# A change to a kernel

A Trainium2 kernel in raw Bass. Each change is traced through the code before it is run; then its result is given, and at the end why.

## The inputs

From the reference program:

~~~python
D_MODEL = 1024
BATCH = 1
SEQ = 256
DEPTH = 2
RET_HEADS = 4
RET_DK = 128
RET_DV = 128
FOX_HEADS = 8
FOX_DH = 64
D_FF = 2816
CHUNK = 128
Q_BLOCK = 128
ROPE_BASE = 10000.0
EPS = 1e-6
RET_QK = RET_HEADS * RET_DK
RET_V = RET_HEADS * RET_DV
FOX_W = FOX_HEADS * FOX_DH
IN_SPLITS = (RET_QK, RET_QK, RET_V, RET_V, FOX_W, FOX_W, FOX_W, FOX_HEADS, D_MODEL, D_MODEL)
IN_COLS = sum(IN_SPLITS)
GRID_W = 64
CTX_LEN = 256
HEAD_DIM = 64
A_Q_HEADS = 16
A_KV_HEADS = 4
A_GROUP = A_Q_HEADS // A_KV_HEADS
WINDOW = 128
BLOCK = 128
B_HEADS = D_MODEL // (2 * HEAD_DIM)
N_EXPERTS = 16
N_GROUPS = 4
GROUP_SIZE = N_EXPERTS // N_GROUPS
TOP_K = 2
GROUP_SCORE_K = 2
D_EXPERT = D_MODEL // 2
ROPE_THETA = 10000.0
N_A_LAYERS = (DEPTH + 1) // 2
N_B_LAYERS = DEPTH // 2
DEEPNORM_ALPHA = (2 * DEPTH) ** 0.25
DEEPNORM_BETA = (8 * DEPTH) ** -0.25
LN_EPS = 1e-6
SUBLN_EPS = 1e-5
NEG_INF = -1e30
ATTN_SCALE = HEAD_DIM ** -0.5
F32 = jnp.float32
_drawn_inputs = setup_inputs
def setup_inputs(seed=0):
    out = dict(first_inputs(seed))
    for name, value in second_inputs(seed + 1).items():
        if name != "x":
            out[name + "_2"] = value
    return out
def setup_inputs(seed=0):
    import zlib
    import numpy as np
    out = dict(_drawn_inputs(seed))
    spreads = {}
    factors = {'norm_ffn1': 3.225,
     'ret_norm': 16.758,
     'norm_ffn2': 3.668,
     'b_ada_2': 3.131,
     'sink_a_2': 56.348,
     'lambda_b_2': 6.026,
     'subln_b_2': 124.097,
     'b_forget': 3.361,
     'norm_final': 3.169}
    for name, (base, spread) in spreads.items():
        noise = np.random.default_rng([zlib.crc32(name.encode()), seed]).standard_normal(out[name].shape)
        drawn = base * np.exp(spread * noise) if base else spread * noise
        out[name] = __import__('jax').numpy.asarray(drawn.astype(out[name].dtype))
    for name, factor in factors.items():
        out[name] = (out[name] * factor).astype(out[name].dtype)
    return out
~~~

## The kernel

This version passes the check below. Parts that the changes do not touch are left out, as marked.

~~~python
from contextlib import ExitStack
import numpy as np
import concourse.bass as bass
from concourse import mybir
P = 128
D = 1024
FF = 2816
NE = 16
DE = 512
ALU = mybir.AluOpType
ACT = mybir.ActivationFunctionType
F32 = mybir.dt.float32
# ... lines 13 to 59 left out
    def up(self, event=None, by=1):
        self.n += by
        if event is not None:
            self.also(event)
        return self.handle, by
    def also(self, event):
        assert event not in self.seen, event
        self.seen[event] = self.n
    def at(self, event):
        return self.handle, (1 if self.known is None else self.known[event])
    def last(self):
        return self.handle, self.n
# ... lines 72 to 74 left out
    def wait_ge(self, handle, value):
        if self.met.get(id(handle), 0) < value:
            self.met[id(handle)] = value
            self.e.wait_ge(handle, value)
class Banks:
    def __init__(self, ids):
        self.ids, self.i = ids, 0
    def take(self):
        self.i += 1
        return self.ids[(self.i - 1) % len(self.ids)]
NRAW = 4
SUB = 1024
NSPLIT = 5
# ... lines 88 to 94 left out
def build(nc, A, out, consts, decay, known):
    with ExitStack() as ctx:
# ... lines 97 to 109 left out
        HB = sb("HB", [P, 2, D])
        GB = sb("GB", [P, 2, D])
        SC = sb("SC", [P, 13700])
# ... lines 113 to 118 left out
        PS = [ctx.enter_context(nc.psum_tensor(f"PS{i}", [P, 512], F32)) for i in range(8)]
# ... lines 120 to 129 left out
        x_in, mod_out, gain_in, hd_out, yd_out, yd_end, xg_in, yf_in, yg_in = ([count(f"{n}{i}") for i in range(2)] for n in (
            "x_landed", "mod_stored", "gain_landed", "hd_stored", "yd_stored", "yd_last_stored", "xg_landed",
            "first_results_landed", "second_results_landed"))
        more_pe, more_act, more_dve, more_gate, more_up, more_down, more_xg, more_yd = (count(f"more_{n}") for n in (
            "pe_done", "act_done", "dve_done", "gate_landed", "up_landed", "down_landed", "xg_landed", "yd_stored"))
        C, at = {}, 0
# ... lines 136 to 146 left out
        sink, subln, rbias, lamb, crow = small(16), small(128), small(16), small(256), small(128)
        stat = small(512)
# ... lines 149 to 158 left out
        rs = [stat[:, t:t + 1] for t in range(2)]
# ... lines 160 to 167 left out
        def heads(t, n):
            return t.rearrange("p (h d) -> p h d", h=n)
        def tile(x, t):
            return x[:, :, t * P:(t + 1) * P]
        def half_of(t, v):
            return t[:, 512 * v:512 * v + 512]
        bank = {}
        freed = [[] for _ in range(8)]
        chunks, parts, of = [], [], {}
# ... lines 177 to 179 left out
        def plan(name, w, k0, nk, c0, ncol, gain, whole=False):
            n, ks, mine = len(chunks), max(1, SUB // ncol), []
            chunks.append((w, k0, nk, c0, ncol, gain))
            for k in range(0, nk, ks):
                mine.append(len(parts))
                if whole:
                    whole_parts.add(len(parts))
                else:
                    splits.append(len(parts))
                parts.append((n, k, min(ks, nk - k)))
            span.append((mine[0], mine[-1]))
            of.setdefault(name, []).extend(mine)
            return mine
        def chunk_ap(n):
            w, k0, nk, c0, ncol, _ = chunks[n]
# ... lines 195 to 206 left out
        def halves_at(m):
            n, _, nk = parts[m]
# ... lines 209 to 221 left out
        def chunk_cuts(m):
            n, k, nk = parts[m]
            w, k0, _, _, ncol, gain = chunks[n]
# ... lines 225 to 233 left out
        def hi_parts(e, q, m, most=NSPLIT):
            for _ in range(min(most, until(m) - split_hi[0])):
                i = split_hi[0]
                j = splits[i]
                split_hi[0] += 1
                n = parts[j][0]
                q.wait_ge(raw_in[n % NRAW].handle, 16 * (n // NRAW + 1))
                if i >= NSPLIT:
                    q.wait_ge(*pe.at(f"used {splits[i - NSPLIT]}"))
                for c, g in chunk_cuts(j):
                    e.activation(HI[:, i % NSPLIT, c], raw_of(j)[:, c], ACT.Copy,
                                 scale=1.0 if g is None else g).then_inc(*hi_done.up())
                hi_done.also(j)
        def lo_parts(e, q, m, most=NSPLIT):
            for _ in range(min(most, until_low(m) - split_lo[0])):
                i = split_lo[0]
                j = splits[i]
                split_lo[0] += 1
                q.wait_ge(*hi_done.at(j))
                for c, g in chunk_cuts(j):
                    hi = HI[:, i % NSPLIT, c].bitcast(F32)
                    if g is None:
                        e.tensor_tensor(LO[:, i % NSPLIT, c], raw_of(j)[:, c], hi, ALU.subtract).then_inc(*lo_done.up())
                    else:
                        e.scalar_tensor_tensor(LO[:, i % NSPLIT, c], raw_of(j)[:, c], g, hi, ALU.mult,
                                               ALU.subtract).then_inc(*lo_done.up())
                lo_done.also(j)
        def load_chunks(e, q, m, end=None):
            while sent[0] < len(chunks):
                n = sent[0]
                if n == end:
                    return
                if any(b <= first_part(n) and b > m for b in edge):
                    return
                if n >= NRAW:
                    j = last_part(n - NRAW)
                    if j in whole_parts:
                        if j >= m:
                            return
                        q.wait_ge(*pe.at(f"used {j}"))
                    else:
                        if turn_of(j) >= until_low(m):
                            return
                        q.wait_ge(*lo_done.at(j))
                sent[0] += 1
                _, _, nk, _, ncol, _ = chunks[n]
                raw = RAW[:, n % NRAW, 0:nk * ncol].rearrange("p (k c) -> p k c", k=nk)
                e.dma_start(raw, chunk_ap(n)).then_inc(*raw_in[n % NRAW].up(by=16))
# ... lines 282 to 291 left out
        def pe_gemm(e, q, name, w, k0, nk, c0, ncol, xh, xl, tiles, banks, first, last, gain=None):
            for m in plan(name, w, k0, nk, c0, ncol, gain):
                _, k, kk = parts[m]
# ... lines 295 to 340 left out
        def pe_turn(e, q, name, srcs, rot):
            b = pe_bank(q, name, rot)
            pe_free(q, b)
            for k, s in enumerate(srcs):
                x = e.matmul(PS[b][:, k * P:k * P + P], s, ident, start=True, stop=True, is_transpose=True)
            x.then_inc(*pe.up(name))
            return b
        def blocks(src, n=4, at=0):
            return [src[:, (at + k) * P:(at + k + 1) * P] for k in range(n)]
        def every(src, n, at=0):
            x = src.rearrange("p (q k) -> p k q", k=n)
            return [x[:, at + k, :] for k in range(4)]
        def turned(name, m=4):
            return PS[bank[name]][:, 0:m * P].rearrange("p (k c) -> p k c", k=m)
# ... lines 355 to 433 left out
                e.tensor_tensor(rs[t], rs[t], C["half"].to_broadcast([P, 1]), ALU.pow).then_inc(
                    *pool.up(f"{s} rs {t}"))
# ... lines 436 to 473 left out
        def pe_ffn_out(e, q, s, w_out, j):
# ... lines 475 to 481 left out
            for k0 in range(0, pc // P, 2):
                for m in plan(f"{s} out {j}", w_out, c0 // P + k0, 2, 0, D, None):
# ... lines 484 to 487 left out
                    for t in range(2):
                        a, b = tile(gh, t)[:, k, :], tile(gl, t)[:, k, :]
                        for h in range(2):
# ... lines 491 to 493 left out
                            hh, ll = half_of(hi[:, 0, :], h), half_of(lo[:, 0, :], h)
# ... lines 495 to 499 left out
        def pe_ffn_end(e, q, s, w_out, c0, gh, gl):
            mine = plan(f"{s} out 5", w_out, c0 // P, 2, 0, D, None)
            for t in range(2):
                for m in mine:
# ... lines 504 to 506 left out
                    for h in range(2):
                        o, hh, ll = PS[4 + 2 * t + h][:, :], half_of(hi[:, 0, :], h), half_of(lo[:, 0, :], h)
# ... lines 509 to 619 left out
        side = {(0, 0): 0, (0, 1): 1, (0, 2): 0, (1, 0): 0, (1, 1): 0, (1, 2): 1}
        def pe_ada(e, q, s, groups):
            for l, g in groups:
                b = 5
                for k in range(8):
                    for m in plan(f"ada {l}{g}{k}", ("w_ada_2", l), k, 1, 2048 * g, 2048, None, whole=True):
                        n = parts[m][0]
                        q.wait_ge(raw_in[n % NRAW].handle, 16 * (n // NRAW + 1))
                        q.wait_ge(*dve.at("c silu"))
                        if k == 0:
                            pe_free(q, b)
                        for j in range(4):
                            x = e.matmul(PS[b][32 * j:32 * j + 32, :], CS[:, k, :], RAW[:, n % NRAW, 512 * j:512 * j + 512],
                                         start=k == 0, stop=k == 7)
                        x.then_inc(*pe.up(f"used {m}"))
                    yield
                pe.also(f"ada {l}{g}")
                freed[b] = [(dve, f"mod {l}{g}")]
        def act_ada(e, q, s, groups, stage, stage_free):
            for i, (l, g) in enumerate(groups):
                v = side[l, g]
                if i < 2:
                    for ev in stage_free(v):
                        q.wait_ge(*ev)
                else:
                    q.wait_ge(*mod_out[v].last())
                for r in range(2):
                    e.dma_start(stage[v][r:P:32, :], A["b_ada_2"][l, 2048 * g:2048 * g + 2048].rearrange(
                        "(j c) -> j c", j=4)).then_inc(*bias_in[v].up(by=16))
                bias_in[v].also(f"bias {l}{g}")
                for k in range(8):
                    if s not in SPLIT_FROM:
                        hi_parts(e, q, of[f"ada {l}{g}{k}"][0])
                    yield
                q.wait_ge(*dve.at(f"mod {l}{g}"))
                for r in range(2):
                    e.dma_start(MOD[l, r, 2048 * g:2048 * g + 2048].rearrange("(j c) -> j c", j=4),
                                stage[v][r:P:32, :]).then_inc(*mod_out[v].up(by=16))
                mod_out[v].also(f"mod {l}{g}")
        def dve_ada(e, q, s, groups, stage):
            for l, g in groups:
                v = side[l, g]
                for k in range(8):
                    if s not in SPLIT_FROM:
                        lo_parts(e, q, of[f"ada {l}{g}{k}"][0])
                    yield
                q.wait_ge(*pe.at(f"ada {l}{g}"))
                q.wait_ge(*bias_in[v].at(f"bias {l}{g}"))
                e.tensor_tensor(stage[v], PS[5][:, :], stage[v], ALU.add).then_inc(*dve.up(f"mod {l}{g}"))
        def sp_ada(e, q, s, groups):
            for l, g in groups:
                for k in range(8):
                    for m in of[f"ada {l}{g}{k}"]:
                        load_chunks(e, q, m)
        M_FILL = [[(0, 0), (0, 1)], [(0, 2)]]
# ... lines 675 to 693 left out
        def pe_mix(e, q, l):
            s, w, gain = f"mix{l}", ("w_in", l), 2 + l
            rot = Banks([0, 1, 2, 3, 6, 7])
            fill = pe_ada(e, q, s, M_FILL[l])
# ... lines 698 to 869 left out
        def act_mix(e, q, l):
            s = f"mix{l}"
            fill = act_ada(e, q, s, M_FILL[l], m_stage, lambda t: [act.at(f"{s} sq {t}")])
# ... lines 873 to 976 left out
        def dve_mix(e, q, l):
            s = f"mix{l}"
            fill = dve_ada(e, q, s, M_FILL[l], m_stage)
# ... lines 980 to 1030 left out
            def decay_spread(t):
                z, _, e2 = (m_lf[:, 24 * t + 8 * i:24 * t + 8 * i + 8] for i in range(3))
# ... lines 1033 to 1056 left out
            def ret_norm(t):
                ss = stat[:, 16 + 4 * t:20 + 4 * t]
                sq = HB[:, t, 512:1024]
# ... lines 1060 to 1066 left out
            def ret_gate(t):
                ss = stat[:, 16 + 4 * t:20 + 4 * t]
# ... lines 1069 to 1148 left out
        def pool_mix(e, q, l):
# ... lines 1150 to 1162 left out
            for t in range(2):
                ss = stat[:, 16 + 4 * t:20 + 4 * t]
                q.wait_ge(*dve.at(f"{s} ret ms {t}"))
                e.tensor_tensor(ss, ss, C["half"].to_broadcast([P, 4]), ALU.pow).then_inc(*pool.up(f"{s} ret rs {t}"))
# ... lines 1167 to 1210 left out
        def dve_last_norm(e, q):
# ... lines 1212 to 1215 left out
            for t in range(2):
                q.wait_ge(*pool.at(f"last rs {t}"))
                e.scalar_tensor_tensor(HB[:, t, :], XL[:, t, :], rs[t], h_sc[0], ALU.mult, ALU.mult).then_inc(*dve.up())
                q.wait_ge(*dve.last())
                e.tensor_tensor(HB[:, t, :], HB[:, t, :], h_sh[0], ALU.add).then_inc(*dve.up(f"qa hid {t}"))
        def dve_last_x(e, q):
            for t in range(2):
                e.scalar_tensor_tensor(XL[:, t, :], XL[:, t, :], rs[t], GB[:, 0, :], ALU.mult, ALU.mult).then_inc(
# ... lines 1224 to 1229 left out
        def dve_small(e, q):
            q.wait_ge(*act.at("lambda exp"))
            e.tensor_tensor(neglam, l2[:, 1:2], l2[:, 0:1], ALU.subtract).then_inc(*dve.up())
            q.wait_ge(*dve.last())
            e.tensor_scalar(neglam, neglam, -LAM_INIT, None, ALU.add).then_inc(*dve.up())
            e.tensor_scalar(negsink, sink, -1.0, None, ALU.mult).then_inc(*dve.up())
            e.tensor_scalar(subln, subln, 1.0 - LAM_INIT, None, ALU.mult).then_inc(*dve.up("small"))
        def pool_last_norm(e, q):
            for t in range(2):
                q.wait_ge(*dve.at(f"last ms {t}"))
                e.tensor_tensor(rs[t], rs[t], C["half"].to_broadcast([P, 1]), ALU.pow).then_inc(
                    *pool.up(f"last rs {t}"))
# ... lines 1242 to 1245 left out
        def dve_modulate_ctx(e, q, s, dsts):
            q.wait_ge(*ctx_in.at("ctx"))
            q.wait_ge(*hid_in[1].at("hid rows 1"))
# ... lines 1249 to 1305 left out
            e.tensor_tensor(mv(g, 1), mv(g, 1), C["half"].to_broadcast([P, 1]), ALU.pow).then_inc(
                *pool.up(f"{s} rstd {g}"))
        def dve_norms(e, q, s, gain, tiles):
            for g in tiles:
# ... lines 1310 to 1316 left out
                e.scalar_tensor_tensor(x, x, mv(g, 1), GB[:, 0, :], ALU.mult, ALU.add).then_inc(
                    *dve.up(f"{s} x {g}"))
        def dve_rope(e, q, src, nh, t, ta, tb, event):
# ... lines 1320 to 1325 left out
            for half in range(2):
                e.tensor_tensor(b5[:, :, :, half, :], src5[:, :, :, 1 - half, :],
                                s4[:, :, half, :].unsqueeze(1).to_broadcast([P, nh, 2, 16]), ALU.mult).then_inc(
# ... lines 1329 to 1341 stand in the diff
            return x.rearrange("p (n v d) -> p n v d", n=4, v=2)
        def a_keys(t):
            return range(4) if t < 2 else range(2, 4)
        def pe_out_T(e, q, s, t, ready, rot):
            q.wait_ge(*dve.at(f"{s} {ready}"))
            for h in range(2):
                b = pe_turn(e, q, f"{s} oT {t}{h}", blocks(HBS[t % 2], 4, 4 * h), rot)
                freed[b] = [(dve, f"{s} oT {t}{h} lo")]
# ... lines 1350 to 1355 stand in the diff
                    pe_hidden_T(e, q, s, (2, 3), HBS, rot2)
# ... lines 1357 to 1363 left out
            for blk in A_BLOCKS:
# ... lines 1365 to 1373 left out
                if last is not None:
                    turn_tok(last)
                last = blk
            turn_tok(last)
# ... lines 1378 to 1384 stand in the diff
                    for u in pair:
                        pe_free(q, pe_bank(q, f"{s} qk {u}", rot3))
# ... lines 1387 to 1394 left out
                    for u in pair:
                        b = bank[f"{s} qk {u}"]
                        if t < 2:
# ... lines 1398 to 1427 stand in the diff
            act_hidden_T(e, q, s, (0, 1, 2, 3))
            def turn_in(blk):
                for t in range(4):
                    dst = a_k4 if blk == 2 else a_q4[:, 4 * blk:4 * blk + 4, :]
                    q.wait_ge(*pe.at(f"{s} tT {blk}{t}"))
                    e.activation(dst[:, :, t * P:t * P + P], turned(f"{s} tT {blk}{t}"),
                                 ACT.Copy, scale=1.0 if blk == 2 else 0.125).then_inc(*act.up(f"{s} tT in {blk}{t}"))
            last = None
            for blk in A_BLOCKS:
# ... lines 1437 to 1440 left out
                for t in range(4):
                    src = PS[bank[f"{s} p{blk} {t}"]][:, :]
                    q.wait_ge(*pe.at(f"{s} p{blk} {t}"))
                    if t >= 2:
                        if last is not None:
                            q.wait_ge(*pe.at(f"{s} tT {last}{t}"))
                        if blk == 2:
                            e.activation(doubled(a_tok[t]), twice(src[:, 0:256]), ACT.Copy).then_inc(
                                *act.up(f"{s} tok {blk}{t}"))
                        else:
                            e.activation(a_tok[t], src, ACT.Copy).then_inc(*act.up(f"{s} tok {blk}{t}"))
                    if blk == 2:
                        if t < 2:
                            q.wait_ge(*dve.at(f"{s} rope {blk}{t}"))
                        e.activation(a_v[:, 256 * t:256 * t + 256], src[:, 256:512], ACT.Copy).then_inc(
# ... lines 1456 to 1458 left out
                    e.activation(l2, l2, ACT.Exp).then_inc(*act.up("lambda exp"))
# ... lines 1460 to 1469 stand in the diff
                    for u in (2 * i, 2 * i + 1):
                        w = P * len(a_keys(u // 16))
                        if u > 7:
                            q.wait_ge(*pe.at(f"{s} pT {u - 8}"))
                        elif u > 5:
                            q.wait_ge(*pool.at(f"{s} tok 11"))
                        else:
                            q.wait_ge(*pe.at(f"{s} tT 13"))
                        e.activation(a_p[u % 8][:, 0:w], PS[bank[f"{s} qk {u}"]][:, 0:w], ACT.Exp, bias=a_nm[:, u:u + 1],
                                     accum_out=a_ss[:, u:u + 1]).then_inc(*act.up(f"{s} exp {u}"))
# ... lines 1480 to 1497 stand in the diff
            lo_parts(e, q, of[f"{s} p2"][0])
            dve_modulate_ctx(e, q, s, HBS)
            dve_hidden_T(e, q, s, (2, 3))
            before = None
            for blk in A_BLOCKS:
                for m in of[f"{s} p{blk}"]:
                    lo_parts(e, q, m)
                for t in range(2):
# ... lines 1506 to 1509 left out
                    dve_rope(e, q, PS[bank[f"{s} p{blk} {t}"]][:, 0:w], w // 64, t, a_p0, a_p1, f"{s} rope {blk}{t}")
                    before = f"{s} tok {blk}{t}"
# ... lines 1512 to 1521 stand in the diff
                        q.wait_ge(*pe.at(f"{s} qk {u}"))
                        e.reduce_max(a_nm[:, u:u + 1], PS[bank[f"{s} qk {u}"]][:, 0:P * len(a_keys(u // 16))], AX,
# ... lines 1524 to 1531 left out
                if 0 <= j < n:
                    c = slice(2 * j, 2 * j + 2)
                    q.wait_ge(*act.at(f"{s} sink exp {j}"))
                    e.tensor_tensor(a_ss[:, c], a_ss[:, c], a_sk[:, c], ALU.add).then_inc(*dve.up())
# ... lines 1536 to 1552 stand in the diff
            for blk in A_BLOCKS:
                for t in range(2):
                    w = 256 if blk == 2 else 512
                    dst, a, b = a_tok[t], a_p0[:, 0:w], a_p1[:, 0:w]
# ... lines 1557 to 1559 left out
                    if last is not None:
                        q.wait_ge(*pe.at(f"{s} tT {last}{t}"))
                    e.tensor_tensor(dst, a, b, ALU.add).then_inc(*pool.up(f"{s} tok {blk}{t}"))
                last = blk
            for u in range(64):
                w = P * len(a_keys(u // 16))
                q.wait_ge(*dve.at(f"{s} den {u // 2}"))
                e.tensor_scalar(a_p[u % 8][:, 0:w], a_p[u % 8][:, 0:w], a_ss[:, u:u + 1], None, ALU.mult).then_inc(
                    *pool.up(f"{s} normed {u}"))
        def sp_attn_a(e, q):
# ... lines 1570 to 1575 stand in the diff
        O_TILES = [(0, 1, 2, 3), (0, 1)]
        O_FROM = ["qa", "qb"]
        def pe_attn_out(e, q, l):
            s, tiles, rot = f"o{l}", O_TILES[l], Banks([0, 1, 2, 3, 4, 6, 7])
# ... lines 1580 to 1585 left out
            for h in range(2):
                bb = [pe_bank(q, f"{s} p{h} {t}", rot) for t in tiles]
                pe_by_tile(e, q, f"{s} p{h}", O_W[l], 512 * h, X4h, X4l, tiles, bb, ready)
                for i, t in enumerate(tiles):
                    freed[bb[i]] = [(dve, f"{s} gated {t}{h}")]
            return rot
# ... lines 1592 to 1600 stand in the diff
            for h in range(2):
                act_hi(e, q, f"{O_FROM[l]} oT {t}{h}", tile(X4h, t)[:, 4 * h:4 * h + 4, :])
            for m in of[f"{s} p0"][1:]:
                hi_parts(e, q, m)
            hi_parts(e, q, of[f"{s} p1"][0])
        def dve_attn_out(e, q, l):
# ... lines 1607 to 1611 left out
            def fold(which):
# ... lines 1613 to 1668 left out
        x_fold_t = SC[:, 12676:13700]
# ... lines 1670 to 1874 left out
        def pe_down(e, q, name, w, xh, xl, banks):
            for k0 in (0, 2):
                for m in plan(name, w, k0, 2, 0, D, None):
# ... lines 1878 to 1880 left out
                    for h in range(2):
                        if k == 0:
                            pe_free(q, banks[h])
                        o, hh, ll = PS[banks[h]][:, :], half_of(hi[:, 0, :], h), half_of(lo[:, 0, :], h)
# ... lines 1885 to 1892 left out
        X_FILL = [[(1, 0)], []]
        x_stage = [x_fold_t[:, 0:512], None]
        def pe_moe(e, q, l, rot):
# ... lines 1896 to 1909 left out
            fill = pe_ada(e, q, s, X_FILL[l])
# ... lines 1911 to 1976 left out
        def act_moe(e, q, l):
# ... lines 1978 to 1986 left out
            fill = act_ada(e, q, s, X_FILL[l], x_stage, lambda v: [])
# ... lines 1988 to 2010 left out
            for i in range(NE + 1):
# ... lines 2012 to 2032 left out
                if i:
# ... lines 2034 to 2036 left out
                    for h in range(2):
# ... lines 2038 to 2040 left out
                        e.activation(half_of(y, h), PS[bank[f"{s} y {i - 1}{h}"]][:, :], ACT.Copy).then_inc(
# ... lines 2042 to 2046 left out
            if l == 1:
                q.wait_ge(*dve.at("o1 x 1"))
                for row, slot in ((A["ln_ffn_g_2"], 1), (A["ln_ffn_b_2"], 0)):
                    e.dma_start(GB[:, slot, :], spread_rows(row[1:2, :])).then_inc(*end_in.up("gains" if slot == 0 else None, by=16))
            act_further(e, q, l)
            if l == 0:
# ... lines 2053 to 2062 stand in the diff
            q.wait_ge(*dve.at(f"{s} weights"))
            e.activation(ya, ya, ACT.Copy, scale=x_s2[:, 12 + t:13 + t]).then_inc(*act.up(f"{s} first {t}"))
# ... lines 2065 to 2080 left out
        def pool_take(e, q, l, t):
            s, side = f"m{l}", slots(l)
# ... lines 2083 to 2104 left out
        def dve_route(e, q, l):
            s, NT = f"m{l}", X_TILES[l]
            N16 = 16 * NT
            sg, bb, ing, _, wgt, slot, t0, t1, t2 = (z[:, 0:N16] for z in x_z)
# ... lines 2109 to 2297 left out
        def sp_moe(e, q, l):
# ... lines 2299 to 2305 left out
            for i in range(NE + 1):
# ... lines 2307 to 2312 left out
                if l == 0 and i == 9:
                    q.wait_ge(*dve.at("m0 fold 1"))
# ... lines 2315 to 2318 left out
        b_q4 = b_q.rearrange("p (n t) -> p n t", n=8)
        b_k4 = b_k.rearrange("p (n t) -> p n t", n=8)
# ... lines 2321 to 2338 stand in the diff
                    b = pe_turn(e, q, f"{s} tT {blk}{t}", blocks(b_tok[t]), rot2)
                    freed[b] = [(act, f"{s} tT in {blk}{t}")]
            for blk in range(6):
# ... lines 2342 to 2350 left out
                    pe_by_tile(e, q, f"{s} p{blk}", ("wqkv_b_2", 0), 512 * blk, X4h, X4l, tiles, bb, ready)
                else:
                    pe_proj(e, q, f"{s} p{blk}", ("wqkv_b_2", 0), 512 * blk, 512, X4h, X4l, tiles, bb)
                for t in tiles:
                    if blk >= 4:
# ... lines 2356 to 2368 stand in the diff
                q.wait_ge(*act.at(f"{s} v 5{t}"))
            n = 16
            for i in range(n + 6):
# ... lines 2372 to 2385 left out
                if 0 <= i - 3 < n:
# ... lines 2387 to 2390 left out
                    q.wait_ge(*act.at(f"{s} pT in {u}"))
                    for k in range(4):
                        x = e.matmul(PS[6 + h // 4][:, P * (h % 4):P * (h % 4) + P], b_pt[u % 2][:, P * k:P * k + P],
                                     b_v[k][:, P * h:P * h + P], start=k == 0, stop=k == 3)
# ... lines 2395 to 2407 stand in the diff
            def turn_in(blk):
                for t in b_tiles(blk):
                    dst = (b_q4 if blk < 2 else b_k4)[:, 4 * (blk % 2):4 * (blk % 2) + 4, t * P:t * P + P]
                    q.wait_ge(*pe.at(f"{s} tT {blk}{t}"))
                    if blk == 0:
                        q.wait_ge(*pe.at(f"{s} hT 11"))
                    e.activation(dst, turned(f"{s} tT {blk}{t}"), ACT.Copy, scale=0.125 if blk < 2 else 1.0).then_inc(
                        *act.up(f"{s} tT in {blk}{t}"))
# ... lines 2416 to 2424 stand in the diff
                    turn_in(blk - 1)
                for t in b_tiles(blk):
                    src = PS[bank[f"{s} p{blk} {t}"]][:, :]
                    if blk >= 4:
                        q.wait_ge(*pe.at(f"{s} p{blk} {t}"))
                        q.wait_ge(*dve.at(f"{s} hid 3"))
                        e.activation(half_of(b_v[t], blk - 4), src, ACT.Copy).then_inc(*act.up(f"{s} v {blk}{t}"))
                    elif t >= 2:
                        q.wait_ge(*pe.at(f"{s} p{blk} {t}"))
                        if blk > 2:
                            q.wait_ge(*pe.at(f"{s} tT {blk - 1}{t}"))
                        e.activation(b_tok[t], src, ACT.Copy).then_inc(*act.up(f"{s} tok {blk}{t}"))
            n = 16
            for i in range(n + 6):
                if i < n:
                    for m in range(2):
                        c = 2 * i + m
                        q.wait_ge(*dve.at(f"{s} nm {i}{m}"))
                        q.wait_ge(*pe.at(f"{s} pT {i - 3}" if i > 2 else f"{s} tT 31"))
# ... lines 2444 to 2448 left out
                if i == 14:
                    for _ in rest:
                        pass
                if 0 <= i - 2 < n:
                    u = i - 2
                    q.wait_ge(*pe.at(f"{s} pT {u}"))
# ... lines 2455 to 2461 stand in the diff
                if i == 18:
                    q.wait_ge(*mod_out[1].at("mod 12"))
                    act_row(e, q, g1_in[0], "o1 gate 0", 1, 0, 2, o_gate[1][0])
        def dve_modulate_b(e, q, t):
            G, B = x_fold[0]
            q.wait_ge(*pool.at(f"m0 rstd {t}"))
# ... lines 2468 to 2470 left out
            e.scalar_tensor_tensor(b_hid[t], b_hid[t], mv(t, 1), B, ALU.mult, ALU.add).then_inc(*dve.up(f"qb hid {t}"))
        def dve_attn_b(e, q):
            s = "qb"
            before = None
            for blk in range(6):
                if blk == 2:
# ... lines 2477 to 2485 stand in the diff
                    if (blk, i) in ((0, 2), (1, 3)):
                        dve_add_up(e, q, 0, 2 + blk)
                    lo_parts(e, q, m)
                if blk < 4:
                    for t in range(2):
                        q.wait_ge(*pe.at(f"{s} p{blk} {t}"))
                        if before is not None:
                            q.wait_ge(*pool.at(before))
# ... lines 2494 to 2499 stand in the diff
                    for m in range(2):
                        q.wait_ge(*pe.at(f"{s} qk {i}{m}"))
                        e.reduce_max(b_nm[:, 2 * i + m:2 * i + m + 1], PS[bank[f"{s} qk {i}{m}"]][:, :], AX,
                                     negate=True).then_inc(*dve.up(f"{s} nm {i}{m}"))
                if 0 <= i - 1 < n:
                    u = i - 1
                    s0, s1, ra = b_ss[:, 2 * u:2 * u + 1], b_ss[:, 2 * u + 1:2 * u + 2], b_ra[:, u:u + 1]
                    p0, p1 = (half_of(b_p[u % 3], m) for m in range(2))
# ... lines 2508 to 2510 left out
                    e.scalar_tensor_tensor(ra, s0, neglam, s1, ALU.mult, ALU.mult).then_inc(*dve.up())
# ... lines 2512 to 2547 stand in the diff
        def pool_attn_b(e, q):
            s = "qb"
            for blk in range(4):
                for t in range(2):
                    q.wait_ge(*dve.at(f"{s} rope {blk}{t}"))
                    if blk:
                        q.wait_ge(*pe.at(f"{s} tT {blk - 1}{t}"))
                    e.tensor_tensor(b_tok[t], b_p1[:, 0:512], b_p1[:, 512:1024], ALU.add).then_inc(
                        *pool.up(f"{s} tok {blk}{t}"))
                if blk < 2:
# ... lines 2558 to 2585 stand in the diff
                e.dma_start(out[0, t * P:t * P + P, :], XL[:, t, :]).then_inc(*out_in.up(by=16))
# ... lines 2587 to 2592 left out
        def _(e):
# ... lines 2594 to 2605 left out
        def _(e):
# ... lines 2607 to 2620 left out
        def _(e):
# ... lines 2622 to 2635 left out
        def _(e):
# ... lines 2637 to 2649 left out
        def _(e):
# ... lines 2651 to 2669 left out
def kernel(**inputs):
# ... lines 2671 to 2680 left out
    _, known = program(None)
    nc, _ = program(known)
    r = _run(nc, [arrays], core_ids=[0])
    return r.results[0]["out_0"]
~~~

## The check

Each version is built for the chip and then run in the instruction-level simulator with its race detector on. The run must end, and the outputs must be finite and agree with the reference within bounds. A version can fail by a data race, a semaphore race, a deadlock, NaN or inf, wrong values, a read of memory that it has not written, or a refusal by the build. The simulator fills memory that was never written with NaN and refuses most reads of bytes that still belong to an earlier tile.

## Change 1, to the kernel above

~~~diff
--- before.py
+++ after.py
@@ -1329,13 +1329,18 @@
                                     *dve.up(event if half else None))
         a_q, a_k, a_v, a_tok0, a_tok1, a_p0, a_p1, a_p2, a_p3 = carve(4096, 2048, 1024, *[512] * 6, limit=10628)
         a_hb = [half_of(HB[:, b, :], v) for b in range(2) for v in range(2)]
-        a_p, a_pt = [a_p2, a_p3, *a_hb[2:], *a_hb[:2], a_p0, a_p1], [a_tok0, a_tok1]
+        a_p = [a_p2, a_p3, *a_hb[2:], *a_hb[:2], a_p0, a_p1]
+        a_pt = [[a_tok0, a_tok1], [SC[:, 12676:13188], SC[:, 13188:13700]]]
+        a_stage = [a_tok1, None]
+        A_FILL = [(1, 1)]
         a_tok = [a_tok0, a_tok1, *a_hb[:2]]
         a_q4 = a_q.rearrange("p (n t) -> p n t", n=8)
         a_k4 = a_k.rearrange("p (n t) -> p n t", n=4)
         a_nm, a_ss, a_sk = stat[:, 64:128], stat[:, 128:192], stat[:, 192:256]
         HBS = [HB[:, 0, :], HB[:, 1, :]]
         A_BLOCKS = (2, 0, 1)
+        def a_copies(j):
+            return dve if j % 2 else act
         def twice(x):
             return x.rearrange("p (n d) -> p n d", n=4).unsqueeze(2).to_broadcast([P, 4, 2, 64])
         def doubled(x):
@@ -1350,6 +1355,7 @@
         def pe_attn_a(e, q):
             s = "qa"
             rot, rot2 = Banks([0, 1, 2, 3]), Banks([4, 5, 6, 7])
+            fill = pe_ada(e, q, s, A_FILL)
             pe_hidden_T(e, q, s, (0, 1), HBS, rot)
             def ready(g):
                 if g == 2:
@@ -1378,7 +1384,9 @@
             rot3 = Banks([0, 1, 2, 3, 4, 5])
             q.wait_ge(*act.at(f"{s} tT in {last}3"))
             n = 32
-            for i in range(n + 4):
+            for i in range(n + 5):
+                if i == 16:
+                    rot3 = Banks([0, 1, 2, 3, 4])
                 if i < n:
                     t, m = i // 8, i % 8
                     pair = (2 * i, 2 * i + 1)
@@ -1398,30 +1406,44 @@
                             o, mask = (PS[b][:, P:256], MK[:, P:256]) if t == 0 else (PS[b][:, 0:P], MK[:, 256:384])
                             e.matmul(o, MK[:, 0:P], mask, start=False, stop=True).then_inc(*pe.up(f"{s} qk {u}"))
                         freed[b] = [(act, f"{s} exp {u}")]
-                if 0 <= i - 4 < n:
-                    j = i - 4
+                if i > 19:
+                    next(fill, None)
+                j = i - 5
+                if 0 <= j < n:
                     t, m, keys = j // 8, j % 8, a_keys(j // 8)
                     if m % 4 == 0:
                         pe_free(q, 6 + m // 4)
-                    q.wait_ge(*act.at(f"{s} pT in {2 * j}"))
-                    q.wait_ge(*dve.at(f"{s} pT in {2 * j + 1}"))
+                    if t < 2:
+                        q.wait_ge(*act.at(f"{s} pT in {2 * j}"))
+                        q.wait_ge(*dve.at(f"{s} pT in {2 * j + 1}"))
+                    else:
+                        q.wait_ge(*a_copies(j).at(f"{s} pT in {2 * j}"))
                     for r, k in enumerate(keys):
                         c = 256 * k + 64 * (m // 2)
                         for v in range(2):
+                            pt = blocks(a_pt[j % 2][v])[r] if t < 2 else blocks(a_pt[j % 2][0])[2 * v + r]
                             x = e.matmul(PS[6 + m // 4][64 * v:64 * v + 64, P * (m % 4):P * (m % 4) + P], a_v[:, c:c + 64],
-                                         a_pt[v][:, P * r:P * r + P], start=r == 0, stop=r == len(keys) - 1)
+                                         pt, start=r == 0, stop=r == len(keys) - 1)
                     x.then_inc(*pe.up(f"{s} pv {j}"))
                     if m % 4 == 3:
                         name = f"{s} oT {t}{m // 4}"
                         bank[name] = 6 + m // 4
                         pe.also(name)
                         freed[6 + m // 4] = [(dve, f"{name} lo")]
-                if 0 <= i - 3 < n:
+                j = i - 3
+                if 0 <= j < 16:
                     for v in range(2):
-                        u = 2 * i - 6 + v
+                        u = 2 * j + v
                         q.wait_ge(*pool.at(f"{s} normed {u}"))
-                        b = pe_turn(e, q, f"{s} pT {u}", blocks(a_p[u % 8], len(a_keys(u // 16))), rot3)
+                        b = pe_turn(e, q, f"{s} pT {u}", blocks(a_p[u % 8]), rot3)
                         freed[b] = [(dve if v else act, f"{s} pT in {u}")]
+                elif 0 <= j < n:
+                    q.wait_ge(*pool.at(f"{s} normed {2 * j + 1}"))
+                    b = pe_turn(e, q, f"{s} pT {2 * j}", blocks(a_p[2 * j % 8], 2) + blocks(a_p[(2 * j + 1) % 8], 2), rot3)
+                    pe.also(f"{s} pT {2 * j + 1}")
+                    freed[b] = [(a_copies(j), f"{s} pT in {2 * j}")]
+            for _ in fill:
+                pass
         def act_attn_a(e, q):
             s = "qa"
             q.wait_ge(*pe.at("ffn3 done"))
@@ -1460,10 +1482,13 @@
                 last = blk
             turn_in(last)
             n = 32
+            fill = act_ada(e, q, s, A_FILL, a_stage, lambda c: [pe.at(f"{s} pv 14")])
             q.wait_ge(*dve.at("small"))
-            for i in range(n + 4):
+            for i in range(n + 5):
+                if i > 19:
+                    next(fill, None)
                 if i >= SPLIT_FROM[s]:
-                    hi_parts(e, q, of[f"{s} p1"][-1], 1)
+                    hi_parts(e, q, of["ada 117"][0], 1)
                 if i < n:
                     c = 2 * i
                     q.wait_ge(*dve.at(f"{s} nm {i}"))
@@ -1480,18 +1505,17 @@
                     q.wait_ge(*dve.at(f"{s} sink {i}"))
                     e.activation(a_sk[:, c:c + 2], a_sk[:, c:c + 2], ACT.Exp).then_inc(*act.up(f"{s} sink exp {i}"))
                 j = i - 3
-                if 0 <= j < n:
-                    k = len(a_keys(j // 8))
+                if 0 <= j < n and (j < 16 or a_copies(j) is act):
                     q.wait_ge(*pe.at(f"{s} pT {2 * j}"))
-                    q.wait_ge(*pe.at(f"{s} pv {j - 1}" if j else f"{s} tT 11"))
-                    e.activation(a_pt[0][:, 0:k * P].rearrange("p (k c) -> p k c", k=k),
-                                 turned(f"{s} pT {2 * j}", k), ACT.Copy).then_inc(*act.up(f"{s} pT in {2 * j}"))
-                j = i - 4
+                    q.wait_ge(*pe.at(f"{s} pv {j - 2}" if j > 1 else f"{s} p1 3"))
+                    e.activation(a_pt[j % 2][0], PS[bank[f"{s} pT {2 * j}"]][:, :], ACT.Copy).then_inc(
+                        *act.up(f"{s} pT in {2 * j}"))
+                j = i - 5
                 if 0 <= j < 24 and j % 4 == 3:
-                    if j == 3:
-                        q.wait_ge(*pe.at(f"{s} p1 3"))
                     t, h = j // 8, j // 4 % 2
                     act_hi(e, q, f"{s} oT {t}{h}", tile(X4h, t)[:, 4 * h:4 * h + 4, :])
+            for _ in fill:
+                pass
         def dve_attn_a(e, q):
             s = "qa"
             dve_hidden_T(e, q, s, (0, 1))
@@ -1512,10 +1536,13 @@
                 if blk == A_BLOCKS[0]:
                     dve_last_x(e, q)
             dve_small(e, q)
+            fill = dve_ada(e, q, s, A_FILL, a_stage)
             n = 32
-            for i in range(n + 4):
+            for i in range(n + 5):
+                if i > 19:
+                    next(fill, None)
                 if i >= SPLIT_FROM[s]:
-                    lo_parts(e, q, of[f"{s} p1"][-1], 1)
+                    lo_parts(e, q, of["ada 117"][0], 1)
                 if i < n:
                     c, m = slice(2 * i, 2 * i + 2), i % 8
                     for u in (2 * i, 2 * i + 1):
@@ -1536,17 +1563,18 @@
                     q.wait_ge(*dve.last())
                     e.reciprocal(a_ss[:, c], a_ss[:, c]).then_inc(*dve.up(f"{s} den {j}"))
                 j = i - 3
-                if 0 <= j < n:
-                    u, k = 2 * j + 1, len(a_keys(j // 8))
+                if 0 <= j < n and (j < 16 or a_copies(j) is dve):
+                    u, v = (2 * j + 1, 1) if j < 16 else (2 * j, 0)
                     q.wait_ge(*pe.at(f"{s} pT {u}"))
-                    q.wait_ge(*pe.at(f"{s} pv {j - 1}" if j else f"{s} tT 11"))
-                    e.tensor_copy(a_pt[1][:, 0:k * P].rearrange("p (k c) -> p k c", k=k),
-                                  turned(f"{s} pT {u}", k)).then_inc(*dve.up(f"{s} pT in {u}"))
-                j = i - 4
+                    q.wait_ge(*pe.at(f"{s} pv {j - 2}" if j > 1 else f"{s} p1 3"))
+                    e.tensor_copy(a_pt[j % 2][v], PS[bank[f"{s} pT {u}"]][:, :]).then_inc(*dve.up(f"{s} pT in {u}"))
+                j = i - 5
                 if 0 <= j < 24 and j % 4 == 3:
                     t, h = j // 8, j // 4 % 2
                     dve_lo(e, q, f"{s} oT {t}{h}", tile(X4l, t)[:, 4 * h:4 * h + 4, :],
                            tile(X4h, t)[:, 4 * h:4 * h + 4, :])
+            for _ in fill:
+                pass
         def pool_attn_a(e, q):
             s = "qa"
             last = None
@@ -1570,6 +1598,7 @@
             for blk in A_BLOCKS:
                 for m in of[f"qa p{blk}"]:
                     load_chunks(e, q, m)
+            sp_ada(e, q, "qa", A_FILL)
         (o_t0, o_t1, o_u0, o_u1, o_u2, o_u3, o_f0, o_f1, o_f2, o_f3) = carve(*[1024] * 10, limit=10628)
         o_gate, o_u, o_fold = [[SC[:, 10628:11652], SC[:, 11652:12676]], [SC[:, 12676:13700]]], [o_u0, o_u1, o_u2, o_u3], [(o_f0, o_f1), (o_f2, o_f3)]
         O_W = [("wo_a_2", 0), ("wo_b_2", 0)]
@@ -1592,9 +1621,8 @@
         def act_attn_out(e, q, l):
             s, tiles, t = f"o{l}", O_TILES[l], O_TILES[l][-1]
             q.wait_ge(*(dve.at("qb normed 1") if l else pe.at("qa pv 31")))
-            if l:
-                for g in (1, 2):
-                    q.wait_ge(*mod_out[side[1, g]].at(f"mod 1{g}"))
+            for g in ((1,), (2,))[l]:
+                q.wait_ge(*mod_out[side[1, g]].at(f"mod 1{g}"))
             for w in range(len(tiles) // 2):
                 act_fold_rows(e, q, s, l, (4, 3), w, *o_fold[w])
             hi_parts(e, q, of[f"{s} p0"][0])
@@ -2053,10 +2081,6 @@
                 hi_parts(e, q, of["qb p0"][0])
             for t in range(2):
                 act_add_up(e, q, l, t)
-        def act_gates(e, q):
-            return act_ada(e, q, "qb", B_FILL[:1], b_stage, lambda v: [dve.at("m0 fold 1")])
-        def act_rest(e, q):
-            return act_ada(e, q, "qb", B_FILL[1:], b_stage, lambda v: [mod_out[0].at("mod 11"), dve.at("qb hid 3")])
         def act_add_up(e, q, l, t):
             s, ya = f"m{l}", x_pair[t % 2][0]
             q.wait_ge(*yf_in[t % 2].at(f"{s} y {t}"))
@@ -2321,18 +2345,13 @@
         b_v = [XC[:, 0, :], XC[:, 1, :], VX[:, 0:1024], VX[:, 1024:2048]]
         b_nm, b_ss, b_ra = stat[:, 64:96], stat[:, 96:128], stat[:, 128:144]
         b_hid = [SC[:, 0:1024], HB[:, 0, :]]
-        b_stage = [x_fold_t[:, 0:512], SC[:, 12288:12800]]
-        B_FILL, B_GAP = [(1, 1), (1, 2)], 5
+        b_stage = [None, SC[:, 12288:12800]]
+        B_FILL = [(1, 2)]
         def b_tiles(blk):
             return (0, 1) if blk < 2 else (0, 1, 2, 3)
         def pe_attn_b(e, q):
             s = "qb"
-            rot, rot2 = Banks([0, 1, 2, 3]), Banks([4, 6, 7])
-            for k0 in (0, 4):
-                plan(f"{s} p0", ("wqkv_b_2", 0), k0, 4, 0, 512, None)
-            gates, rest = pe_ada(e, q, s, B_FILL[:1]), pe_ada(e, q, s, B_FILL[1:])
-            for _ in range(B_GAP):
-                next(gates)
+            rot, rot2 = Banks([0, 1, 2, 3]), Banks([4, 5, 6, 7])
             def turn_tok(blk):
                 for t in b_tiles(blk):
                     q.wait_ge(*(pool if t < 2 else act).at(f"{s} tok {blk}{t}"))
@@ -2356,13 +2375,11 @@
                         freed[bb[t]] = [(act, f"{s} v {blk}{t}")]
                     else:
                         freed[bb[t]] = [(dve, f"{s} rope {blk}{t}") if t < 2 else (act, f"{s} tok {blk}{t}")]
-                if blk < 8 - B_GAP:
-                    next(gates)
-                if blk == 8 - B_GAP:
-                    for _ in gates:
-                        pass
                 if 0 < blk < 5:
                     turn_tok(blk - 1)
+            for k0 in (0, 4):
+                plan("o1 p0", O_W[1], k0, 4, 0, 512, None)
+            rest = pe_ada(e, q, s, B_FILL)
             rot3 = Banks([0, 1, 2, 3, 4])
             q.wait_ge(*act.at(f"{s} tT in 33"))
             for t in range(4):
@@ -2395,13 +2412,12 @@
                     x.then_inc(*pe.up(f"{s} pv {u}"))
                     if h % 4 == 3:
                         freed[6 + h // 4] = [(dve, f"{s} half {t}{h // 4}")]
-                if i - 6 == 7:
+                if i - 7 == 7:
                     pe_out_T(e, q, s, 0, "normed 0", rot3)
         def act_attn_b(e, q):
             s = "qb"
             q.wait_ge(*pe.at("m0 done"))
-            gates, rest = act_gates(e, q), act_rest(e, q)
-            next(gates)
+            rest = act_ada(e, q, s, B_FILL, b_stage, lambda v: [dve.at("qb hid 3")])
             act_hidden_T(e, q, s, (0, 1))
             for t in (2, 3):
                 act_add_up(e, q, 0, t)
@@ -2416,9 +2432,6 @@
             for blk in range(6):
                 if blk == 2:
                     act_hidden_T(e, q, s, (2, 3))
-                if blk == 5:
-                    for _ in gates:
-                        pass
                 for m in of[f"{s} p{blk}"]:
                     hi_parts(e, q, m)
                 if 0 < blk < 5:
@@ -2455,7 +2468,7 @@
                     q.wait_ge(*pe.at(f"{s} pv {u - 2}" if u > 1 else f"{s} tT 33"))
                     e.activation(b_pt[u % 2].rearrange("p (k c) -> p k c", k=4), turned(f"{s} pT {u}"),
                                  ACT.Copy).then_inc(*act.up(f"{s} pT in {u}"))
-                if i - 6 == 7:
+                if i - 7 == 7:
                     q.wait_ge(*pe.at(f"{s} p5 3"))
                     for h in range(2):
                         act_hi(e, q, f"{s} oT 0{h}", tile(X4h, 0)[:, 4 * h:4 * h + 4, :])
@@ -2477,9 +2490,6 @@
                     lo_parts(e, q, of[f"{s} p2"][0])
                     dve_modulate_folded(e, q, s, "m0", 1, HBS, *x_fold[1], lambda t: q.wait_ge(*pe.at(f"{s} hT 01")))
                     dve_hidden_T(e, q, s, (2, 3))
-                if blk == 4:
-                    for _ in dve_ada(e, q, s, B_FILL[:1], b_stage):
-                        pass
                 if blk == 5:
                     dve_norms(e, q, "m0", "m0 again", (0, 1))
                 for i, m in enumerate(of[f"{s} p{blk}"]):
@@ -2494,6 +2504,7 @@
                         dve_rope(e, q, PS[bank[f"{s} p{blk} {t}"]][:, :], 8, t, b_p1[:, 0:512], b_p1[:, 512:1024],
                                  f"{s} rope {blk}{t}")
                         before = f"{s} tok {blk}{t}"
+            lo_parts(e, q, of["o1 p0"][0])
             n = 16
             for i in range(n + 6):
                 if i < n:
@@ -2512,36 +2523,38 @@
                     q.wait_ge(*dve.last())
                     e.scalar_tensor_tensor(p0, p1, ra, p0, ALU.mult, ALU.add).then_inc(*dve.up(f"{s} weighed {u}"))
                 if i == 12:
-                    for _ in dve_ada(e, q, s, B_FILL[1:], b_stage):
+                    for _ in dve_ada(e, q, s, B_FILL, b_stage):
                         pass
                 u = i - 4
                 if 0 <= u < n and u % 4 == 3:
                     t, hh = u // 8, u // 4 % 2
-                    hb, sq = half_of(HBS[t], hh), half_of(GB[:, t, :], hh)
+                    hb = half_of(HBS[t], hh)
                     r = b_ss[:, 16 * t + 8 * hh:16 * t + 8 * hh + 8].rearrange("p (h m) -> p h m", m=2)[:, :, 0]
-                    ss = stat[:, 480 + 8 * t + 4 * hh:484 + 8 * t + 4 * hh]
                     e.reciprocal(r, r).then_inc(*dve.up())
                     q.wait_ge(*dve.last())
                     q.wait_ge(*pe.at(f"{s} pv {u}"))
                     q.wait_ge(*pe.at(f"{s} hT {2 + t}1"))
                     e.tensor_tensor(heads(hb, 4), heads(PS[6 + hh][:, :], 4), r.unsqueeze(2).to_broadcast([P, 4, P]),
                                     ALU.mult).then_inc(*dve.up(f"{s} half {t}{hh}"))
-                    q.wait_ge(*dve.last())
-                    e.tensor_tensor(sq, hb, hb, ALU.mult).then_inc(*dve.up())
-                    q.wait_ge(*dve.last())
+                u = i - 5
+                if 0 <= u < n and u % 4 == 3:
+                    t, hh = u // 8, u // 4 % 2
+                    sq, ss = half_of(GB[:, t, :], hh), stat[:, 480 + 8 * t + 4 * hh:484 + 8 * t + 4 * hh]
+                    q.wait_ge(*pool.at(f"{s} squared {t}{hh}"))
                     e.reduce_sum(ss, heads(sq, 4), AX).then_inc(*dve.up(f"{s} squares {t}{hh}"))
                     q.wait_ge(*dve.last())
                     e.tensor_scalar(ss, ss, 1.0 / 128, 1e-5, ALU.mult, ALU.add).then_inc(*dve.up(f"{s} ms {t}{hh}"))
-                    if hh == 1:
-                        ss, hb = stat[:, 480 + 8 * t:488 + 8 * t], HBS[t]
-                        for v in range(2):
-                            q.wait_ge(*pool.at(f"{s} rs {t}{v}"))
-                        e.tensor_tensor(heads(hb, 8), heads(hb, 8), ss.unsqueeze(2).to_broadcast([P, 8, P]),
-                                        ALU.mult).then_inc(*dve.up())
-                        q.wait_ge(*dve.last())
-                        e.tensor_tensor(heads(hb, 8), heads(hb, 8), subln.unsqueeze(1).to_broadcast([P, 8, P]),
-                                        ALU.mult).then_inc(*dve.up(f"{s} normed {t}"))
-                if i - 6 == 7:
+                u = i - 6
+                if 0 <= u < n and u % 4 == 3:
+                    t, hh = u // 8, u // 4 % 2
+                    hb, ss = half_of(HBS[t], hh), stat[:, 480 + 8 * t + 4 * hh:484 + 8 * t + 4 * hh]
+                    q.wait_ge(*pool.at(f"{s} rs {t}{hh}"))
+                    e.tensor_tensor(heads(hb, 4), heads(hb, 4), ss.unsqueeze(2).to_broadcast([P, 4, P]),
+                                    ALU.mult).then_inc(*dve.up())
+                    q.wait_ge(*dve.last())
+                    e.tensor_tensor(heads(hb, 4), heads(hb, 4), subln.unsqueeze(1).to_broadcast([P, 4, P]),
+                                    ALU.mult).then_inc(*dve.up(f"{s} normed {t}" if hh else None))
+                if i - 7 == 7:
                     for h in range(2):
                         dve_lo(e, q, f"{s} oT 0{h}", tile(X4l, 0)[:, 4 * h:4 * h + 4, :],
                                tile(X4h, 0)[:, 4 * h:4 * h + 4, :])
@@ -2558,28 +2571,28 @@
                     pool_stats(e, q, "m0", 2 + blk)
             for t in range(2):
                 for hh in range(2):
-                    ss = stat[:, 480 + 8 * t + 4 * hh:484 + 8 * t + 4 * hh]
+                    ss, sq, hb = (stat[:, 480 + 8 * t + 4 * hh:484 + 8 * t + 4 * hh], half_of(GB[:, t, :], hh),
+                                  half_of(HBS[t], hh))
+                    q.wait_ge(*dve.at(f"{s} half {t}{hh}"))
+                    e.tensor_tensor(sq, hb, hb, ALU.mult).then_inc(*pool.up(f"{s} squared {t}{hh}"))
                     q.wait_ge(*dve.at(f"{s} ms {t}{hh}"))
                     e.tensor_tensor(ss, ss, C["half"].to_broadcast([P, 4]), ALU.pow).then_inc(
                         *pool.up(f"{s} rs {t}{hh}"))
         def sp_attn_b(e, q):
-            gates = [m for k in range(8) for m in of["ada 11%d" % k]]
-            for m in of["qb p0"] + gates[:B_GAP]:
-                load_chunks(e, q, m, parts[of["qb p1"][0]][0])
+            for m in of["qb p0"]:
+                load_chunks(e, q, m, parts[of["qb p2"][0]][0])
             for t in range(2):
                 q.wait_ge(*yf_in[t].at(f"m0 y {t}"))
                 q.wait_ge(*yg_in[t].at(f"m0 y {t}"))
-            if B_GAP < 8:
-                load_chunks(e, q, gates[B_GAP])
             for blk in range(6):
                 if blk == 4:
                     q.wait_ge(*dve.at("o0 x 3"))
                     sp_ffn_gains(e, q, 0, "m0 again")
                 for m in of[f"qb p{blk}"]:
                     load_chunks(e, q, m)
-                if blk and B_GAP + blk < 8:
-                    load_chunks(e, q, gates[B_GAP + blk])
-            sp_ada(e, q, "qb", B_FILL[1:])
+            for m in of["o1 p0"]:
+                load_chunks(e, q, m)
+            sp_ada(e, q, "qb", B_FILL)
         def sp_end(e, q):
             for t in range(2):
                 q.wait_ge(*dve.at(f"m1 x {t}"))
~~~

### Trace

1. Hunks in order.
- `a_pt` becomes two pairs, pair 1 at `SC[:, 12676:13700]`; `a_stage[0] = a_tok1`; `A_FILL = [(1, 1)]`; `a_copies`.
- `pe_attn_a`: ada fill (bank 5) for `i > 19`; `rot3` loses bank 5 at `i == 16`; pv lag 5; transposes for `j >= 16` share one bank.
- `act_attn_a`, `dve_attn_a`: fill; split bound `ada 117`; copies wait on `pv {j-2}` or `p1 3`; oT lag 5; `p1 3` wait at `j == 3` removed.
- `sp_attn_a`: `sp_ada`.
- `act_attn_out`: waits `mod 11` for l=0, `mod 12` for l=1.
- `act_gates`, `act_rest` removed; `B_FILL = [(1, 2)]`; `rot2` regains bank 5; `o1 p0` planned early; oT 0 moves to i=14.
- `dve_attn_b`: square moves to Pool; norm split over lags 4, 5, 6.
- `sp_attn_b`: gate loads removed, `o1 p0` loads added.

2. First writes to `a_pt[0]`, which is `a_tok0, a_tok1`. At j=0 ACT writes `a_tok0` and DVE writes `a_tok1`. Their last readers are the PE token transposes `tT 10`, `tT 11`. The wait changed from `tT 11` to `p1 3`. With `A_BLOCKS = (2, 0, 1)`, `turn_tok(last)` after the loop issues `tT 1t` after `p1`, so `p1 3` alone does not cover them. Both copies first wait `pe.at(pT {u})`, which is issued later on PE. The Trainium skill, "TensorE: Matmul & The Clock Gate", states that matmuls start and end in program order, so `pT 0` complete implies `tT 11` complete. Pool's write of `a_tok` precedes `tT 11`, so the write-after-write is ordered too.

3. Rotation of `a_pt`. Copy j writes pair `j % 2` after `pv {j-2}`, the last reader of that pair. On PE, iteration i issues pv (i−5) before pT (i−3), so `pv j-2` and `pT j` both fall in iteration j+3, pv first. No cycle forms: pv j (iteration j+5) needs copy j, which needs only PE work of iteration j+3. For j=16 ACT writes `a_pt[0][0]` after `pv 14`; for j=17 DVE writes `a_pt[1][0]` after `pv 15`, whose slot ACT last wrote at j=15, ordered through that pv. The layout is u-even blocks 0,1, then u-odd blocks 0,1, read as `[2 * v + r]`, which matches. `pT in {2j}` is raised on `a_copies(j)` and waited on the same counter. `normed {2j+1}` on Pool's counter is a count that includes `normed {2j}`.

4. Pair 1 at 12676:13700 is also `x_fold_t` and `o_gate[1][0]`, used in later phases. `o_gate[0]` ends at 12676, so it does not overlap. What used these bytes before qa is in lines left out. The removed `p1 3` wait for `act_hi` is now met earlier on the same ACT queue at j=0.

5. Bank 5. Iterations 0–15 take: 2 banks for i=0..2, 4 for i=3..15, 6+52=58 takes. The last takes of bank 5 have index 5 mod 6, i.e. index 53, the last take of i=14 (i=14 covers 50–53): `pT 23`, freed by DVE `pT in 23`. i=15 takes 54–57, banks 0–3. The first fill step at i=20 calls `pe_free(q, 5)`, which waits that event. Bank 5 is then kept out of `rot3`. After the ada, `freed[5] = mod 11`; the o0 rotation omits 5, and the m0 ada frees it through `pe_free`.

6. Five-bank rotation from i=16: i=16 takes qk32→0, qk33→1, pT26→2, pT27→3; i=17 qk34→4, qk35→0, pT28→1, pT29→2. qk35 waits `exp 32` (ACT i=16), which needs `nm 16` and `pT 24` (PE i=15). pT29 waits `pT in 26` (ACT i=16). All are earlier work. Bank 0 at i=16 held index 54, qk30, freed by `exp 30`. From i=19 only three banks are taken per trip.

7. Stage `a_tok1` for ada (1,1), `side = 0`. The last reader as `a_pt[0][1]` is `pv 14` (j=14; j=16 onward uses only `[0]`). ACT at i=20 waits `pv 14` (PE i=19), then issues the bias DMAs. These fill rows `r:P:32`; the other rows hold finite probabilities from DVE's j=14 copy. DVE's add writes the whole stage after `bias 11` and `ada 11`; its own earlier write is ordered via `pv 14` and the DMA. Generators yield 8 times, at i=20..27, and run their tail at i=28. PE's `pe.also("ada 11")` at i=28 takes the count after qk of i=28. DVE at the top of i=28 waits it; qk 56, 57 need only banks freed at i≤27. ACT at the top of i=28 waits `mod 11`, which DVE raises before any i=28 dependence on ACT. No deadlock.

8. The store of `mod 11` reads `a_tok1` = `SC[7168+512 : 8192]` = 7680:8192. In o0 the carve gives `o_f1` = 7168:8192, written by `act_fold_rows`. The new wait `mod_out[0].at("mod 11")` for l=0 precedes it, which closes this overlap. For l=1, `mod 11` was already met on ACT. `mod_out[0]` sees `mod 02`, `mod 11`, then `mod 10` in m0; `bias_in[0]` likewise. Each pair of DMAs is waited in full before the next pair: `bias 10` is issued after ACT waited `mod 11`. The m0 stage reuse previously guarded by `m0 fold 1` is gone with the stage.

9. Chunk stream. The ada 11 chunks follow `qa p1` in plan order, and `sp_ada` loads them in that order; whole chunks beyond NRAW wait `used {j}`. The split bound `ada 117` lets `o0 p0` splits start from `SPLIT_FROM`; such a split needs chunks loaded after `ada 117`, whose RAW slot frees at `used ada 114` (PE i=24). `until` and `SPLIT_FROM` are left out. In qb, `o1 p0` is planned before ada 12; DVE's `lo_parts(o1 p0[0])` before the loop waits on `hi_done` for each part that it splits, and ACT's `hi_parts` have to run that far ahead. The removed code used the same two-step `plan` for `qb p0`; how `pe_by_tile` reuses a planned name is left out, and so is where block 0 of qb must now plan itself.

10. qb norm. Square on Pool reads `HBS` and writes `GB`, both SBUF, after `half {t}{hh}`. DVE timeline: half at i=7, 11, 15, 19; reduce at 8, 12, 16, 20; normalise at 9, 13, 17, 21; the loop ends at i=21, so all run. Pool order squared→pow alternates consistently: `squared 01` needs i=11, after `ms 00` at i=8. The in-place write of `hb` follows `squared` (waited at lag 5) and `rs`. `normed t` rises at hh=1 after its own wait on `dve.last()`, which covers the hh=0 half. `normed 0` at i=13 serves PE at i=14; `normed 1` at i=21. Earlier `GB` readers in `dve_norms` precede `half`, and DVE waits `dve.last()` just before `half`, so they have completed when Pool writes. DVE at i=14 raises oT lo; PE's `pe_out_T` at i=14 needs only `normed 0` and banks freed earlier.

11. Weighing. No printed line shows a certain fault. The riskiest new access is the bias DMA and store on `a_tok1`, closed by the wait on `pv 14` and by `mod_out[0].at("mod 11")` in `act_attn_out`. Residual risk lies in the split and chunk schedule and in prior use of 12676:13700. The forecast is a pass.

Verdict before the run: it passes the check (chance of passing: 62 in 100).

### Result

The version passed the check.

## Why change 1 passed

A near version failed with a data race:

~~~text
RaceCondition: Single-core race (core 0)
WRITE(SC) without proper synchronization with prior op READ(SC) which is PE instruction #5907, but this WRITE is only synchronized with PE instructions through #5906.
Prior Instruction I-6725 :  PE Matmult wait:S[pool_done]>=42 out=[dt.float32@PS5_set:[[512, 128], [1, 128]]] in=[dt.float32@CN_set:[[1461, 128], [1, 128]], dt.float32@SC_set+7680:[[13700, 128], [1, 128]]] start_tensor_calc=True stop_tensor_calc=True is_transpose=True tile_size=(128, 128) tile_position=(0, 0) 
Current Instruction I-18869 : DVE Memset out=[dt.float32@SC_set+7680:[[13700, 128], [1, 512]]] mode=Const constant=0  update:S[dve_done]++1
~~~

From that version to this one:

~~~diff
--- before.py
+++ after.py
@@ -1233,5 +1233,4 @@
             q.wait_ge(*dve.last())
             e.tensor_scalar(neglam, neglam, -LAM_INIT, None, ALU.add).then_inc(*dve.up())
-            e.memset(a_stage[0], 0.0).then_inc(*dve.up())
             e.tensor_scalar(negsink, sink, -1.0, None, ALU.mult).then_inc(*dve.up())
             e.tensor_scalar(subln, subln, 1.0 - LAM_INIT, None, ALU.mult).then_inc(*dve.up("small"))
@@ -2506,4 +2505,5 @@
                                  f"{s} rope {blk}{t}")
                         before = f"{s} tok {blk}{t}"
+            lo_parts(e, q, of["o1 p0"][0])
             n = 16
             for i in range(n + 6):
~~~

The tightest place is `a_tok1`, at `SC` offset 4096+2048+1024+512 = 7680, which the change uses as token tile, as `a_pt[0][1]` and as `a_stage[0]`. The near version added `e.memset(a_stage[0], 0.0)` in `dve_small`, a function with no wait on PE. The message names that pair: the DVE memset I-18869 at `SC_set+7680` against the PE transpose I-6725, which reads the same bytes after a wait on `pool_done`, likely the token transpose `tT 01`: Pool's `tok 10` waits for `tT 00`, the transpose issued just before it, while no printed wait ahead of the memset reaches `tT 10`. The message points to the rule: a write needs a semaphore path from an earlier read of the same bytes on another engine, and this one covered PE only through #5906, not #5907.

In the passing version DVE first writes `a_tok1` in the j=0 copy, after `q.wait_ge(*pe.at(f"{s} pT {u}"))`. That matmul is issued after the token transposes, and the Trainium skill, "TensorE: Matmul & The Clock Gate", states that matmuls start and end in program order. The bias DMAs wait `pe.at(f"{s} pv 14")`, the last PE read of that tile. No memset is needed: rows outside `r:P:32` already hold the finite values of the j=14 copy, and the store reads only `r:P:32`. `mod_out[side[1, g]].at(f"mod 1{g}")` in `act_attn_out` keeps the `o_fold` rows off those bytes until the store lands. A chip run of either version: not run.

The trace in hindsight. Steps 2 and 7 decided it: the `pT` wait covers `tT 11`, and `pv 14` guards the stage.

Step 6, "From i=19 only three banks are taken per trip", is too wide: three for i=19..31, one for i=32..34, none for i=35, 36.

Step 8's list for `mod_out[0]` and `bias_in[0]` leaves out group (0, 0), which also has `side` 0 and comes first.

Step 9, "RAW slot frees at `used ada 114` (PE i=24)", fits only the first chunk after `ada 117`; `o0 p0` likely has two, the second waiting `used` of `ada 115` at i=25.

Steps 4 and 9 rested on left-out lines (earlier use of 12676:13700, `until`, `SPLIT_FROM`, `pe_by_tile`), and parts of steps 5, 8 and 10 on `pe_free`, `act_fold_rows` and `dve_norms`. The pass settles these doubts for the simulator only.

To carry over. When a change points a staging buffer at bytes that an earlier phase still uses, resolve the alias to its offset and check that every new write, an initialising memset included, follows a wait covering the last reader on another engine.
